# A change to a kernel

A Trainium2 kernel in Tile. Each change is traced through the code before it is run; then its result is given, and at the end why.

## The inputs

From the reference program:

~~~python
D_MODEL = 1024
BATCH = 1
SEQ = 256
DEPTH = 4
CTX_LEN = 256
GRID_W = 64
N_MIXERS = 3
N_SGU_LAYERS = (DEPTH + 2) // 3
N_RWKV_LAYERS = (DEPTH + 1) // 3
N_MLA_LAYERS = DEPTH // 3
RMS_EPS = 1e-6
SGU_WIDTH = 2 * D_MODEL
SGU_CHUNK = 128
SGU_GROUPS = 8
SGU_GROUP_W = SGU_WIDTH // SGU_GROUPS
RWKV_HEAD = 64
RWKV_WIDTH = D_MODEL
RWKV_HEADS = RWKV_WIDTH // RWKV_HEAD
RWKV_DECAY_LORA = 64
RWKV_ICLR_LORA = 64
RWKV_LN_EPS = 64e-5
RWKV_N_LERP = 6
MLA_HEADS = 16
MLA_NOPE = 128
MLA_ROPE = 64
MLA_QK_DIM = MLA_NOPE + MLA_ROPE
MLA_VDIM = 128
MLA_Q_RANK = 768
MLA_KV_RANK = 256
MLA_WIDTH = MLA_HEADS * MLA_VDIM
MLA_QBLOCK = 128
MLA_SCALE = MLA_QK_DIM ** -0.5
ROPE_BASE = 10000.0
ROPE_FREQS_PER_AXIS = MLA_ROPE // 4
kernel_name = 'hybrid_sgu_rwkv7_mla_dit_trunk'
~~~

The reference program's inputs, by name, type and shape:

~~~text
x: float32 [1, 256, 1024]
c: float32 [1, 1024]
ctx: float32 [1, 256, 1024]
c_ctx: float32 [1024]
ada_w: float32 [4, 1024, 3072]
ada_b: float32 [4, 3072]
sgu_w_in: float32 [2, 1024, 6144]
sgu_gain: float32 [2, 2048]
sgu_w_s: float32 [2, 8, 128, 128]
sgu_b_s: float32 [2, 8, 128]
sgu_w_out: float32 [2, 2048, 1024]
rwkv_mu: float32 [1, 6, 1024]
rwkv_w_in: float32 [1, 4, 1024, 1024]
rwkv_w_lora1: float32 [1, 2, 1024, 64]
rwkv_w_lora2: float32 [1, 2, 64, 1024]
rwkv_w0: float32 [1, 2, 1024]
rwkv_a_lora1: float32 [1, 2, 1024, 64]
rwkv_a_lora2: float32 [1, 2, 64, 1024]
rwkv_a0: float32 [1, 2, 1024]
rwkv_k_k: float32 [1, 1024]
rwkv_k_a: float32 [1, 1024]
rwkv_r_k: float32 [1, 16, 64]
rwkv_ln_gain: float32 [1, 1024]
rwkv_ln_bias: float32 [1, 1024]
rwkv_w_out: float32 [1, 1024, 1024]
mla_w_in: float32 [1, 1024, 3136]
mla_q_norm: float32 [1, 768]
mla_kv_norm: float32 [1, 256]
mla_w_uq: float32 [1, 768, 3072]
mla_w_ukv: float32 [1, 256, 4096]
mla_qk_gain_q: float32 [1, 192]
mla_qk_gain_k: float32 [1, 192]
mla_w_out: float32 [1, 2048, 1024]
~~~

## The kernel

This version passes the check below. Parts that the changes do not touch are left out, as marked.

~~~python
from contextlib import ExitStack
import numpy as np
import concourse.bass as bass
import concourse.tile as tile
from concourse import mybir
F32 = mybir.dt.float32
F32R = mybir.dt.float32r
AF = mybir.ActivationFunctionType
ALU = mybir.AluOpType
AX = mybir.AxisListType
PSUM = bass.MemoryType.PSUM
D = 1024
KD = 8
T = 512
RMS_EPS = 1e-6
def fm_tiles(w, kb, ob):
    n = w.shape[1] // (ob * 128)
    return np.ascontiguousarray(w.reshape(kb, 128, n, ob * 128).transpose(2, 1, 0, 3).reshape(n, 128, kb * ob * 128))
def tm_tiles(w, kc, nc=512):
    k, n = w.shape
    t = w.reshape(k // (128 * kc), kc, 128, n // nc, nc).transpose(3, 0, 2, 1, 4)
    return np.ascontiguousarray(t.reshape(-1, 128, kc * nc))
def cols(v):
    return v.reshape(-1, 128).T
def layout(inp):
    a = {k: np.asarray(v) for k, v in inp.items()}
    o = {}
# ... lines 28 to 41 stand in the diff
    for c, nm in enumerate("rkvz"):
        o["rw_" + nm] = fm_tiles(a["rwkv_w_in"][0, c], 8, 2)
    o["rw_o"] = fm_tiles(a["rwkv_w_out"][0], 8, 2)
    for nm in "wa":
        o[f"rw_{nm}1"] = fm_tiles(a[f"rwkv_{nm}_lora1"][0].transpose(1, 0, 2).reshape(D, 128), 8, 1)
        o[f"rw_{nm}2"] = a[f"rwkv_{nm}_lora2"][0].reshape(128, D)
    o["rw_vec"] = np.stack([cols(a["rwkv_mu"][0, c]) for c in range(6)]
# ... lines 49 to 52 left out
    o["masks"] = np.tile(np.concatenate([strict, incl], 1), (2, 1))
    o["bd"] = np.kron(np.eye(2, dtype=f), np.ones((64, 64), f))
    w = a["mla_w_in"][0]
    o["ml_cq"] = fm_tiles(w[:, 0:768], 8, 2)
    o["ml_ckv"] = fm_tiles(w[:, 768:1024], 8, 2)
    wr = w[:, 1024:1088]
    o["ml_kr"] = fm_tiles(np.concatenate([wr, wr], 1), 8, 1)
# ... lines 60 to 70 stand in the diff
    ti = np.arange(256)
    inv = (10000.0 ** (-np.arange(16, dtype=f) / f(16))).astype(f)
    ang = np.concatenate([(ti // 64).astype(f)[:, None] * inv, (ti % 64).astype(f)[:, None] * inv], 1)
    o["rope"] = np.stack([np.tile(fn(ang).astype(f).T, (4, 1)) for fn in (np.cos, np.sin)], 1)
    sw = np.zeros((64, 64), f)
    sw[np.arange(32) + 32, np.arange(32)] = -1.0
    sw[np.arange(32), np.arange(32) + 32] = 1.0
    o["swap"] = np.kron(np.eye(2, dtype=f), sw)
    o["ident"] = np.eye(128, dtype=f)
    o["sel2"] = (np.arange(128)[:, None] % 32 == np.arange(2)[None, :]).astype(f)
    return {k: np.ascontiguousarray(v) for k, v in o.items()}
def body(tc, I, out, upto=4, dbg=None):
# ... lines 83 to 92 stand in the diff
            return env["a"].tile(list(shape), dtype, tag="b", name=name, bufs=env["nb"])
        return env["a"].tile(list(shape), dtype, tag="a", name=name, bufs=env["na"])
# ... lines 95 to 108 stand in the diff
        t = const.tile(list(shape), F32, name=name)
        nc.sync.dma_start(out=t, in_=src)
        return t
    cond = load("cond", I["cond"], [128, KD, 2])
    xT = const.tile([128, KD, T], F32, name="xT")
    for k in range(KD):
        nc.sync.dma_start(out=xT[:, k, :], in_=I["xT"][:, k, :])
    ident = load("ident", I["ident"], [128, 128])
    sel2 = load("sel2", I["sel2"], [128, 2])
    ada_b = load("ada_b", I["ada_b"], [128, 4, 24])
    ones = const.tile([128, 128], F32, name="ones")
    nc.gpsimd.memset(ones, 1.0)
    eps = const.tile([128, 1], F32, name="eps")
    nc.gpsimd.memset(eps, RMS_EPS)
    def wload(src, n=2048):
# ... lines 124 to 131 stand in the diff
    scp = const.tile([128, KD, 32], F32, name="scp")
    nc.gpsimd.memset(scp, 0.0)
    th = small("th", [128, KD, 2])
    S.activation(th, cond, AF.Tanh, scale=0.5)
# ... lines 136 to 148 stand in the diff
                for kk in range(4):
                    k = h * 4 + kk
                    PE.matmul(pm[32 * kk:32 * kk + 32, :], scp[:, k, :], raws[h][:, kk * 512:(kk + 1) * 512],
                              start=(h == 0), stop=(h == 1), tile_position=(0, 32 * kk))
            m4 = at("m4")
            V.tensor_copy(m4, pm)
# ... lines 155 to 173 stand in the diff
        return [(c, max(t0, 256 * c), 256 * c + 256) for c in range(2) if 256 * c + 256 > t0]
# ... lines 175 to 184 stand in the diff
        r = norm_rstd(t0)
        for k in range(KD):
            h = at("h")
            V.tensor_tensor(h[:, t0:T], xT[:, k, t0:T], r[:, t0:T], ALU.mult)
            for c, a, b in segs(t0):
                S.activation(h[:, a:b], h[:, a:b], AF.Identity, scale=m[:, 8 + k, c:c + 1], bias=m[:, k, c:c + 1])
            split(h[:, t0:T], hs[k][:, :, t0:T])
    def pair(name, n=T):
        return env["a"].tile([128, 2, n], F32R, tag="p" if n == T else "a", name=name, bufs=env["npair"] if n == T else env["na"])
# ... lines 194 to 196 left out
    def mm3(p, whi, wlo, x, start, stop):
        if x.shape[2] == 256:
            PE.matmul(p, whi, x, start=start, stop=False)
            PE.matmul(p[:, 0:256], wlo, x[:, 0], start=False, stop=stop)
        else:
            PE.matmul(p, whi, x[:, 0], start=start, stop=False)
            PE.matmul(p, whi, x[:, 1], start=False, stop=False)
            PE.matmul(p, wlo, x[:, 0], start=False, stop=stop)
    def both(p, n, name="pb"):
        t = at(name, shape=(128, n))
        S.copy(t, p[:, 0:n])
# ... lines 208 to 222 stand in the diff
                                           in1=xT[:, o, t0:T], op0=ALU.mult, op1=ALU.add)
            else:
                for c, a, b in segs(t0):
                    V.scalar_tensor_tensor(out=xT[:, o, a:b], in0=p[:, a:b], scalar=m[:, 16 + o, c:c + 1],
                                           in1=xT[:, o, a:b], op0=ALU.mult, op1=ALU.add)
            if sq:
# ... lines 229 to 235 stand in the diff
        gain = load(f"sgu_gain{j}", I[f"sgu_gain{j}"], [128, 16])
        ws = env["a"].tile([128, 8, 128], F32, tag="ws", name="ws")
        nc.sync.dma_start(out=ws, in_=I[f"sgu_ws{j}"])
        bs = env["a"].tile([128, 8, 128], F32, tag="bs", name="bs")
        nc.sync.dma_start(out=bs, in_=I[f"sgu_bs{j}"])
# ... lines 241 to 247 left out
        for c in range(4):
            pv = {tb: ps("pv") for tb in tbs}
            for half in range(2):
                whi, wlo = wload(I[f"sgu_v{j}"][c * 2 + half])
                for kk in range(4):
                    k = half * 4 + kk
                    for tb in tbs:
                        sl = slice(tb * 128, tb * 128 + 128)
                        ws_ = slice(kk * 512, kk * 512 + 512)
                        PE.matmul(pv[tb], hs[k][:, 0, sl], whi[:, ws_], start=k == 0, stop=False)
                        PE.matmul(pv[tb], hs[k][:, 0, sl], wlo[:, ws_], start=False, stop=False)
                        PE.matmul(pv[tb], hs[k][:, 1, sl], whi[:, ws_], start=False, stop=k == 7)
            for tb in tbs:
                if tb % 2 == 0:
                    v2 = env["a"].tile([128, 2, T], F32, tag="p", name="v", bufs=env["npair"])
                v[c, tb] = v2[:, tb % 2, :]
# ... lines 264 to 269 stand in the diff
        for c in range(4):
            for tb in tbs:
                V.tensor_scalar(v[c, tb], v[c, tb], rs[:, tb:tb + 1], None, ALU.mult)
        sT = []
        nb = n // 128
        for g in range(8):
            pu, pz = [], []
            for nm, dst in (("u", pu), ("z", pz)):
                whi, wlo = wload(I[f"sgu_{nm}{j}"][g])
                for b in range(2):
                    p = ps("p" + nm)
                    for k in range(KD):
                        sl = slice(k * 256 + b * 128, k * 256 + b * 128 + 128)
                        mm3(p, whi[:, sl], wlo[:, sl], hs[k][:, :, t0:T], k == 0, k == 7)
                    dst.append(both(p, 256, nm) if n == 256 else p)
            for b in range(2):
# ... lines 286 to 291 left out
                tz, gu, mx = at("tz", shape=(128, n)), at("gu", shape=(128, n)), at("mx", shape=(128, n))
# ... lines 293 to 295 left out
                V.tensor_tensor(gu, gu, tz, ALU.mult)
                V.scalar_tensor_tensor(out=mx.rearrange("p (c q) -> p c q", c=nb),
                                       in0=pm[:, 0:n].rearrange("p (c q) -> p c q", c=nb), scalar=gh[:, q:q + 1],
                                       in1=bh[:, g, None, :].to_broadcast([128, nb, 128]), op0=ALU.mult, op1=ALU.add)
                V.tensor_tensor(mx, mx, gu, ALU.mult)
# ... lines 301 to 307 stand in the diff
        masks = load("masks", I["masks"], [128, 128])
        bd = load("bd", I["bd"], [128, 128])
        bdm = const.tile([128, 128], F32, name="bdm")
        V.tensor_scalar(bdm, bd, 1.0 / 64, None, ALU.mult)
        half = const.tile([128, 5, 8], F32, name="half")
        V.tensor_scalar(half[:, 0:4, :], vec[:, 6:10, :], 0.5, None, ALU.mult)
        V.tensor_scalar(half[:, 4, :], vec[:, 11, :], 0.5, None, ALU.mult)
        kab = const.tile([128, 8], F32, name="kab")
        V.tensor_scalar(kab, half[:, 4, :], -1.0, 1.0, ALU.mult, ALU.add)
        eps12 = const.tile([128, 1], F32, name="eps12")
        nc.gpsimd.memset(eps12, 1e-12)
# ... lines 319 to 332 stand in the diff
                p = hx.tile([128, 2, 258], F32, tag="hp", name="hp", bufs=8)
                nc.gpsimd.memset(p[:, :, 0:258:257], 0.0)
                t = at("t")
                V.tensor_tensor(t, xT[:, k, :], rstd, ALU.mult)
                for c in range(2):
                    S.activation(p[:, c, 1:257], t[:, c * 256:(c + 1) * 256], AF.Identity, scale=m[:, 8 + k, c:c + 1], bias=m[:, k, c:c + 1])
# ... lines 339 to 353 left out
            def proj(src, ob, n, xs, evac):
                for o in range(n):
                    if o % ob == 0:
                        hi, lo = wload(src[o // ob], 1024 * ob)
                    p = ps("pj")
                    for k in range(KD):
# ... lines 360 to 366 stand in the diff
                def f(o, p):
                    t = hx.tile([128, T], F32, tag="ev", name="ev", bufs=4)
                    if nm == "z":
                        S.activation(t, p, AF.Tanh, scale=0.5)
                        V.scalar_tensor_tensor(out=t, in0=t, scalar=1.0, in1=p, op0=ALU.add, op1=ALU.mult)
                    else:
                        S.copy(t, p)
                    spill[nm, o] = dp.tile([128, T], F32, name=f"{nm}{o}")
                    nc.sync.dma_start(out=spill[nm, o], in_=t)
                return f
            for c, nm in ((1, "k"), (0, "r"), (2, "v"), (3, "z")):
                proj(I["rw_" + nm], 2, 8, lerp(c), keep(nm))
# ... lines 379 to 385 stand in the diff
        nc.gpsimd.memset(cmask, 1.0)
        nc.gpsimd.memset(cmask[:, :, 0:1], 0.0)
        Pt = [st(f"P{i}", [128, 8, 65], 1) for i in range(2)]
        for p in Pt:
            nc.gpsimd.memset(p[:, :, 0:1], 1.0)
        Xb = [st(f"X{i}", [128, 32, 64], 1) for i in range(1)]
# ... lines 392 to 399 left out
        NF, NU = 15, 28
        def features(g, f, pr):
# ... lines 402 to 411 left out
            ko, ro, vo = fetch("k", o), fetch("r", o), fetch("v", o)
            kk = st("f", [128, T], NF)
            S.activation(kk, ko, AF.Identity, scale=vec[:, 10, o:o + 1])
            sq = st("f", [128, T], NF)
# ... lines 416 to 421 left out
            for n in range(2):
# ... lines 423 to 456 left out
                else:
                    vr = st("f", [128, T], NF)
                    S.copy(seg(vr), rev(vo, 1))
                    f["v"][lane] = vr
            V.tensor_tensor(seg(kd[0]), seg(kd[0]), rev(kd[1], 1), ALU.add)
# ... lines 462 to 468 stand in the diff
            EA, ER, BK, UV, H0 = sc
            lanes = [pr, 2 + pr]
            for i2 in range(4):
                ER[pr, i2] = st("u", [128, 2, 2, 2, 64], NU)
                UV[pr, i2] = st("u", [128, 2, 2, 2, 64], NU)
                pv = ps("pv")
# ... lines 475 to 477 left out
                for ii in range(2):
                    i = i2 * 2 + ii
                    ts = slice(i * 64, i * 64 + 64)
                    for n, l in enumerate(lanes):
                        for kind in range(2):
                            for h in range(2):
                                hs, os_ = slice(64 * h, 64 * h + 64), slice(64 - 64 * h, 128 - 64 * h)
                                src = f["BK"[kind]][l]
                                PE.matmul(pe5[h][(hs, os_)[kind], ii, n], src[hs, ts], f["AR"][l][hs, i, :, :], start=True, stop=True)
                        for h in range(2):
                            hs, os_ = slice(64 * h, 64 * h + 64), slice(64 - 64 * h, 128 - 64 * h)
# ... lines 489 to 499 left out
            for i4 in range(2):
                pt = [ps("pbk") for h in range(2)]
                pt4 = [p.rearrange("p (i n k) -> p i n k", i=4, n=2) for p in pt]
                for ii in range(4):
                    ts = slice((i4 * 4 + ii) * 64, (i4 * 4 + ii) * 64 + 64)
                    for n, l in enumerate(lanes):
                        for kind in range(2):
                            for h in range(2):
                                hs, os_ = slice(64 * h, 64 * h + 64), slice(64 - 64 * h, 128 - 64 * h)
# ... lines 509 to 514 left out
                for ii in range(4):
                    i = i4 * 4 + ii
                    for n, l in enumerate(lanes):
                        for h in range(2):
                            hs, os_ = slice(64 * h, 64 * h + 64), slice(64 - 64 * h, 128 - 64 * h)
# ... lines 520 to 522 left out
        def inverse(g, EA):
# ... lines 524 to 531 left out
            dg = Tm.rearrange("p t s -> p (t s)")[:, 0:1024:33]
# ... lines 533 to 570 left out
        def chain(g, f, sc, X):
# ... lines 572 to 574 left out
            for i in range(8):
                i2, ii = i // 2, i % 2
                for pr in range(2):
# ... lines 578 to 580 left out
                    p2 = lambda nm: ps(nm)[:, 0:128].rearrange("p (n v) -> p n v", n=2)
# ... lines 582 to 607 left out
                    py = [ps("py")[:, 0:64] for n in range(2)]
# ... lines 609 to 611 left out
                    for n, l, h, hs in heads:
                        PE.matmul(py[n][hs], uv[:, h, ii, n], er[:, h, ii, n], start=s0 is None, stop=True)
                    for n, l in enumerate(lanes):
                        S.copy(Y[:, l, i * 64:i * 64 + 64], py[n])
                    if i < 7:
                        Sst[pr] = Sn
            return Y
# ... lines 619 to 632 stand in the diff
                rsqrt_bc(sq, pq, 1.0, epsln)
                V.tensor_tensor(y, y, sq, ALU.mult)
                S.activation(y, y, AF.Identity, scale=vec[:, 13, o:o + 1], bias=vec[:, 14, o:o + 1])
                V.tensor_tensor(y, y, f["bonus"][pr], ALU.add)
# ... lines 637 to 639 left out
        for g in range(4):
            f = {"AR": [None] * 4, "B": [None] * 4, "K": [None] * 4, "PC": st("PC", [128, 4, 8], 2), "bonus": [None] * 2, "v": [None] * 4}
            sc = ([st("EA", [128, 32, 64], 2) for h in range(2)], {}, {}, {}, {})
# ... lines 643 to 646 left out
            Y = chain(g, f, sc, X)
            finish(g, f, Y)
        sstack.close()
        with phase("1o", 6, 8):
            for o in range(KD):
                t = at("s")
# ... lines 653 to 665 stand in the diff
            nc.sync.dma_start(out=rope, in_=I["rope"])
            swap = tl("swap", [128, 128], 1)
            nc.sync.dma_start(out=swap, in_=I["swap"])
# ... lines 669 to 857 stand in the diff
            store(k)
    ctx.close()
def kernel(**inputs):
    import concourse.bacc as _bacc
# ... lines 862 to 873 left out
~~~

## The check

Each version is built for the chip and then run in the instruction-level simulator with its race detector on. The run must end, and the outputs must be finite and agree with the reference within bounds. A version can fail by a data race, a semaphore race, a deadlock, NaN or inf, wrong values, a read of memory that it has not written, or a refusal by the build. The simulator fills memory that was never written with NaN and refuses most reads of bytes that still belong to an earlier tile. Tile gives a tile its slot at its first write; tiles of one tag take their slots in the order in which the code first writes them, while other ready work may be reordered; a deadlock over slots is found when the kernel is built. The race detector takes semaphore waits and drains, with what follows from them, as order. Queue order serves between TensorE's matmuls and transposes, except in the row-tile case below; on another engine it does not order a compute instruction's write after an earlier compute instruction's read, whatever the distance. It also counts as data races, when nothing orders them, two engines on one PSUM bank and 32-partition quadrant, reads included; two matmuls from different row tiles of one tiling mode into one bank and quadrant; and two Pool instructions in which different Q7 cores both read or both write the same 16 partitions, the cores being counted from each operand's start partition. A wait on an engine's compute instruction covers its earlier compute instructions. Most reads of SBUF or PSUM bytes last written under another tensor's name are refused, padding included.

## Change 1, to the kernel above

~~~diff
--- before.py
+++ after.py
@@ -28,14 +28,16 @@
     f = np.float32
     o["xT"] = np.concatenate([a["ctx"][0], a["x"][0]], 0).T.reshape(KD, 128, T).transpose(1, 0, 2)
     o["cond"] = np.stack([cols(a["c_ctx"]), cols(a["c"][0])], -1)
-    o["ada_w"] = a["ada_w"].reshape(4, KD, 128, 6, 512).transpose(0, 3, 2, 1, 4).reshape(4, 6, 128, KD * 512)
+    o["ada_w0"] = a["ada_w"][0].reshape(KD, 128, 6, 512).transpose(2, 1, 0, 3).reshape(6, 128, KD * 512)
+    o["ada_wT"] = a["ada_w"][1:4].transpose(0, 2, 1).reshape(3, 12, 2, 128, D).transpose(0, 1, 3, 2, 4).reshape(3, 12, 128, 2 * D)
+    o["condr"] = np.stack([a["c_ctx"], a["c"][0]])[None]
     o["ada_b"] = np.stack([cols(a["ada_b"][i]) for i in range(4)], 1)
     for j in range(2):
         w = a["sgu_w_in"][j]
         o[f"sgu_u{j}"] = fm_tiles(w[:, 0:2048], 8, 2)
         o[f"sgu_v{j}"] = tm_tiles(w[:, 2048:4096], 4)
         o[f"sgu_z{j}"] = fm_tiles(w[:, 4096:6144], 8, 2)
-        o[f"sgu_o{j}"] = fm_tiles(a["sgu_w_out"][j], 16, 1)
+        o[f"sgu_o{j}"] = np.concatenate([fm_tiles(a["sgu_w_out"][j][i * D:(i + 1) * D], 8, 2) for i in range(2)])
         o[f"sgu_gain{j}"] = cols(a["sgu_gain"][j])
         o[f"sgu_ws{j}"] = a["sgu_w_s"][j].transpose(2, 0, 1)
         o[f"sgu_bs{j}"] = np.broadcast_to(a["sgu_b_s"][j][None], (128, 8, 128))
@@ -60,11 +62,11 @@
     o["ml_z"] = fm_tiles(w[:, 1088:3136], 8, 2)
     uq = a["mla_w_uq"][0].reshape(768, 16, 192)
     o["ml_qn"] = fm_tiles(np.ascontiguousarray(uq[:, :, 0:128]).reshape(768, 2048), 6, 2)
-    o["ml_qr"] = fm_tiles(np.ascontiguousarray(uq[:, :, 128:192]).reshape(768, 1024), 6, 2)
+    qr = fm_tiles(np.ascontiguousarray(uq[:, :, 128:192]).reshape(768, 1024), 6, 1)
     ukv = a["mla_w_ukv"][0].reshape(256, 16, 256)
-    o["ml_kv"] = np.concatenate([fm_tiles(np.ascontiguousarray(ukv[:, :, 0:128]).reshape(256, 2048), 2, 4),
-                                 tm_tiles(np.ascontiguousarray(ukv[:, :, 128:256]).reshape(256, 2048), 2)], 2)
-    o["ml_o"] = fm_tiles(a["mla_w_out"][0], 16, 1)
+    o["ml_kv"] = np.concatenate([fm_tiles(np.ascontiguousarray(ukv[:, :, 0:128]).reshape(256, 2048), 2, 2),
+                                 tm_tiles(np.ascontiguousarray(ukv[:, :, 128:256]).reshape(256, 2048), 2, 256), qr], 2)
+    o["ml_o"] = np.concatenate([fm_tiles(a["mla_w_out"][0][i * D:(i + 1) * D], 8, 2) for i in range(2)])
     gq, gk = a["mla_qk_gain_q"][0], a["mla_qk_gain_k"][0]
     o["ml_vec"] = np.concatenate([cols(a["mla_q_norm"][0]), cols(a["mla_kv_norm"][0])]
                                  + [np.stack([g[0:128], np.tile(g[128:192], 2)], 1) for g in (gq, gk)], 1)
@@ -83,10 +85,20 @@
     nc = tc.nc
     ctx = ExitStack()
     const = ctx.enter_context(tc.tile_pool(name="const", bufs=1))
-    pp = ctx.enter_context(tc.tile_pool(name="ps", bufs=8, space=PSUM))
     V, S, PE = nc.vector, nc.scalar, nc.tensor
-    def ps(name):
-        return pp.tile([128, 512], F32, tag="ps", name=name)
+    def ps(name, tag=None):
+        tag = tag or env["ps"][0][0]
+        return env["pp"].tile([128, 512], F32, tag=tag, name=name, bufs=dict(env["ps"])[tag])
+    def pool(stack, name, **kw):
+        return stack.enter_context(tc.tile_pool(name=name, bufs=1, reuse_waits="tile", **kw))
+    def act_set(name):
+        tc.keep_in_program_order(S.preload_act_table_set(name))
+    def interleave(*flows):
+        flows = [iter(f) for f in flows]
+        while flows:
+            for f in list(flows):
+                if next(f, flows) is flows:
+                    flows.remove(f)
     env = {}
     def at(name, dtype=F32, shape=(128, 512)):
         if shape[1] <= 256 and env["nb"]:
@@ -95,14 +107,15 @@
     def small(name, shape, dtype=F32):
         return const.tile(list(shape), dtype, name=name)
     class phase:
-        def __init__(self, name, na, npair, raw=3, nb=0):
-            self.name, self.na, self.npair, self.raw = name, na, npair, raw
-            env["nb"] = nb
+        def __init__(self, name, na, npair, raw=3, nb=0, psum=(("ps", 8),)):
+            self.name = name
+            self.set = {"na": na, "npair": npair, "raw": raw, "nb": nb, "ps": psum}
         def __enter__(self):
             self.stack = ExitStack()
-            env["w"] = self.stack.enter_context(tc.tile_pool(name="w" + self.name, bufs=2))
-            env["a"] = self.stack.enter_context(tc.tile_pool(name="a" + self.name, bufs=1))
-            env["na"], env["npair"], env["raw"] = self.na, self.npair, self.raw
+            env.update(self.set)
+            env["w"] = pool(self.stack, "w" + self.name)
+            env["a"] = pool(self.stack, "a" + self.name)
+            env["pp"] = pool(self.stack, "p" + self.name, space=PSUM)
         def __exit__(self, *e):
             self.stack.close()
     def load(name, src, shape):
@@ -124,8 +137,8 @@
         wp = env["w"]
         raw = wp.tile([128, 2048], F32, tag="raw", name="raw", bufs=env["raw"])
         nc.sync.dma_start(out=raw[:, :n], in_=src)
-        hi = wp.tile([128, 2048], F32R, tag="hi", name="hi")
-        lo = wp.tile([128, 2048], F32R, tag="lo", name="lo")
+        hi = wp.tile([128, 2048], F32R, tag="hi", name="hi", bufs=2)
+        lo = wp.tile([128, 2048], F32R, tag="lo", name="lo", bufs=2)
         S.copy(hi[:, :n], raw[:, :n])
         V.tensor_tensor(lo[:, :n], raw[:, :n], hi[:, :n], ALU.subtract)
         return hi, lo
@@ -136,13 +149,13 @@
     V.scalar_tensor_tensor(out=th, in0=th, scalar=1.0, in1=cond, op0=ALU.add, op1=ALU.mult)
     V.tensor_scalar(scp[:, :, 0:2], th, 0.5, None, ALU.mult)
     mods = [const.tile([128, 24, 2], F32, name=f"mod{i}") for i in range(4)]
-    def ada(i):
+    def ada_first(chunks):
         pt = ps("adaT")
-        for n in range(6):
+        for n in chunks:
             raws = []
             for h in range(2):
                 raw = env["w"].tile([128, 2048], F32, tag="raw", name="raw", bufs=env["raw"])
-                nc.sync.dma_start(out=raw, in_=I["ada_w"][i, n, :, h * 2048:(h + 1) * 2048])
+                nc.sync.dma_start(out=raw, in_=I["ada_w0"][n, :, h * 2048:(h + 1) * 2048])
                 raws.append(raw)
             pm = ps("adap")
             for h in range(2):
@@ -155,19 +168,45 @@
             for q in range(4):
                 f = n * 4 + q
                 PE.matmul(pt[:, 2 * f:2 * f + 2], m4[:, q * 128:(q + 1) * 128], sel2, start=True, stop=True)
-        m = mods[i]
-        for c in range(2):
-            V.tensor_tensor(m[:, :, c], pt[:, 0:48].rearrange("p (f c) -> p f c", c=2)[:, :, c], ada_b[:, i, :], ALU.add)
-        V.tensor_scalar(m[:, 8:16, :], m[:, 8:16, :], 1.0, None, ALU.add)
-        return m
-    state = {"acc": None}
+            f = slice(n * 4, n * 4 + 4)
+            for c in range(2):
+                V.tensor_tensor(mods[0][:, f, c], pt[:, 0:48].rearrange("p (f c) -> p f c", c=2)[:, f, c], ada_b[:, 0, f], ALU.add)
+            if n in (2, 3):
+                V.tensor_scalar(mods[0][:, f, :], mods[0][:, f, :], 1.0, None, ALU.add)
+    def ada_rest():
+        with ExitStack() as stack:
+            p = pool(stack, "ada")
+            scb = p.tile([128, 2, D], F32, name="scb")
+            t = p.tile([128, 2, D], F32, tag="raw", name="t", bufs=2)
+            nc.sync.dma_start(out=scb, in_=I["condr"].to_broadcast([128, 2, D]))
+            S.activation(t, scb, AF.Tanh, scale=0.5)
+            V.scalar_tensor_tensor(out=t, in0=t, scalar=1.0, in1=scb, op0=ALU.add, op1=ALU.mult)
+            V.tensor_scalar(scb, t, 0.5, None, ALU.mult)
+            junk = p.tile([128, D], F32, name="junk")
+            for i in range(1, 4):
+                m = mods[i]
+                for t in range(12):
+                    raw = p.tile([128, 2, D], F32, tag="raw", name="adaw", bufs=2)
+                    nc.sync.dma_start(out=raw, in_=I["ada_wT"][i - 1, t].rearrange("p (f k) -> p f k", f=2))
+                    for f in range(2):
+                        for c in range(2):
+                            if c or (i < 3 and (i < 2 or t < 8)):
+                                V.scalar_tensor_tensor(out=junk, in0=raw[:, f, :], scalar=1.0, in1=scb[:, c, :], op0=ALU.mult,
+                                                       op1=ALU.mult, accum_out=m[:, t * 2 + f, c:c + 1])
+                    yield
+                for c in range(2):
+                    n = 24 if c or i < 2 else 16 if i < 3 else 0
+                    if n:
+                        V.tensor_tensor(m[:, 0:n, c], m[:, 0:n, c], ada_b[:, i, 0:n], ALU.add)
+                        V.tensor_scalar(m[:, 8:16, c], m[:, 8:16, c], 1.0, None, ALU.add)
+    accp = pool(ctx, "acc")
+    state = {"acc": accp.tile([128, T], F32, name="acc")}
     def sq_add(k, t0):
         n = T - t0
         if k == 0:
-            state["acc"] = at("acc")
             S.activation(state["acc"][:, t0:T], xT[:, k, t0:T], AF.Square)
         else:
-            sq = at("sq")
+            sq = accp.tile([128, T], F32, tag="sq", name="sq", bufs=2)
             S.activation(sq[:, t0:T], xT[:, k, t0:T], AF.Square)
             V.tensor_tensor(state["acc"][:, t0:T], state["acc"][:, t0:T], sq[:, t0:T], ALU.add)
     def segs(t0):
@@ -175,10 +214,10 @@
     def rsqrt_bc(dst, src, scale, bias):
         S.activation(dst, src, AF.Ln, scale=scale, bias=bias)
         S.activation(dst, dst, AF.Exp, scale=-0.5)
-    def norm_rstd(t0):
+    def norm_rstd(t0, r=None):
         p = ps("ssq")
         PE.matmul(p[:, t0:T], ones, state["acc"][:, t0:T], start=True, stop=True)
-        r = at("rstd")
+        r = at("rstd") if r is None else r
         rsqrt_bc(r[:, t0:T], p[:, t0:T], 1.0 / D, eps)
         return r
     def norm_mod(m, t0, hs):
@@ -208,15 +247,14 @@
         if n == 256:
             V.tensor_tensor(t, t, p[:, 256:512], ALU.add)
         return t
-    def out_proj(src, kb, sT, m, t0, sq=True, done=None):
-        ob = 16 // kb
+    def out_proj(src, sT, m, t0, sq=True, done=None):
         for o in range(KD):
             p = ps("op")
-            if o % ob == 0:
-                hi, lo = wload(src[o // ob])
-            for k in range(kb):
-                sl = slice((k * ob + o % ob) * 128, (k * ob + o % ob + 1) * 128)
-                mm3(p, hi[:, sl], lo[:, sl], sT[k], k == 0, k == kb - 1)
+            if o % 2 == 0:
+                hi, lo = wload(src[o // 2])
+            for k in range(8):
+                sl = slice((k * 2 + o % 2) * 128, (k * 2 + o % 2 + 1) * 128)
+                mm3(p, hi[:, sl], lo[:, sl], sT[k], k == 0, k == 7)
             if t0:
                 for c in range(2):
                     V.scalar_tensor_tensor(out=xT[:, o, t0:T], in0=p[:, c * 256:c * 256 + 256], scalar=m[:, 16 + o, 1:2],
@@ -229,7 +267,7 @@
                 sq_add(o, t0)
             if done:
                 done(o)
-    def sgu(j, m, t0, done=None):
+    def sgu(j, m, t0, done=None, mid=None):
         n = T - t0
         tbs = list(range(t0 // 128, 4))
         hs = [pair("hp") for _ in range(KD)]
@@ -264,6 +302,8 @@
                 S.activation(v[c, tb], pv[tb], AF.Gelu_apprx_tanh)
                 sq = at("vsq")
                 S.activation(sq, v[c, tb], AF.Square, accum_out=ss[:, tb, c:c + 1])
+        if mid:
+            mid()
         rs = const.tile([128, 4], F32, tag="rs", name="rs")
         V.tensor_reduce(out=rs[:, t0 // 128:], in_=ss[:, t0 // 128:, :], op=ALU.add, axis=AX.X)
         rsqrt_bc(rs[:, t0 // 128:], rs[:, t0 // 128:], 1.0 / 2048, eps)
@@ -301,7 +341,10 @@
                 s = pair("s", n)
                 split(mx, s)
                 sT.append(s)
-        out_proj(I[f"sgu_o{j}"], 16, sT, m, t0, sq=j == 0, done=done)
+            if g % 4 == 3:
+                last = g == 7
+                out_proj(I[f"sgu_o{j}"][4 * (g // 4):4 * (g // 4) + 4], sT, m, t0, sq=last and j == 0, done=done if last else None)
+                sT = []
     KAPPA2 = 0.5 * float(np.exp(-0.5))
     def rwkv(m):
         vec = load("rw_vec", I["rw_vec"], [128, 15, 8])
@@ -319,14 +362,14 @@
         epsln = const.tile([128, 1], F32, name="epsln")
         nc.gpsimd.memset(epsln, 64e-5)
         lstack = ExitStack()
-        lp = lstack.enter_context(tc.tile_pool(name="rkv", bufs=1, side="right"))
+        lp = pool(lstack, "rkv", side="right")
         wl = lp.tile([128, T], F32, name="wl")
         al = lp.tile([128, T], F32, name="al")
         dp = lstack.enter_context(tc.tile_pool(name="dram", bufs=1, space=bass.MemoryType.DRAM))
         spill = {}
         hstack = ExitStack()
         with phase("1", 5, 16):
-            hx = hstack.enter_context(tc.tile_pool(name="hx", bufs=1, side="right"))
+            hx = pool(hstack, "hx", side="right")
             hp, xx = [], []
             rstd = norm_rstd(0)
             for k in range(KD):
@@ -360,7 +403,6 @@
                         sl = slice((k * ob + o % ob) * 128, (k * ob + o % ob + 1) * 128)
                         mm3(p, hi[:, sl], lo[:, sl], xs[k], k == 0, k == KD - 1)
                     evac(o, p)
-            ada(2)
             proj(I["rw_w1"], 1, 1, lerp(4), lambda o, p: S.activation(wl, p, AF.Tanh))
             proj(I["rw_a1"], 1, 1, lerp(5), lambda o, p: S.copy(al, p))
             def keep(nm):
@@ -379,7 +421,9 @@
             hstack.close()
         sT = [None] * KD
         sstack = ExitStack()
-        sp = sstack.enter_context(tc.tile_pool(name="scan", bufs=1))
+        sp = pool(sstack, "scan")
+        env["ps"] = (("ps", 8),)
+        env["pp"] = pool(sstack, "pscan", space=PSUM)
         def st(tag, shape, bufs, dtype=F32):
             return sp.tile(list(shape), dtype, tag=tag, name=tag, bufs=bufs)
         cmask = st("cmask", [128, 8, 64], 1)
@@ -462,7 +506,7 @@
             V.scalar_tensor_tensor(out=kd[0], in0=kd[0], scalar=vec[:, 12, o:o + 1], in1=ro, op0=ALU.mult, op1=ALU.mult)
             p = ps("bon")
             PE.matmul(p, bd, kd[0], start=True, stop=True)
-            b = st("bonus", [128, T], 4)
+            b = st("bonus", [128, T], 2)
             V.tensor_tensor(b, p, vo, ALU.mult)
             f["bonus"][pr] = b
         def scores(f, sc, pr):
@@ -619,14 +663,14 @@
         def finish(g, f, Y):
             for pr in range(2):
                 o = g * 2 + pr
-                z = st("fin", [128, T], 4)
+                z = st("fin", [128, T], 3)
                 nc.sync.dma_start(out=z, in_=spill["z", o])
-                y = st("fin", [128, T], 4)
+                y = st("fin", [128, T], 3)
                 V.tensor_tensor(seg(y), seg(Y[:, pr, :]), rev(Y[:, 2 + pr, :], 1), ALU.add)
                 pm = ps("pmean")
                 PE.matmul(pm, bdm, y, start=True, stop=True)
                 V.tensor_tensor(y, y, pm, ALU.subtract)
-                sq = st("fin", [128, T], 4)
+                sq = st("fin", [128, T], 3)
                 S.activation(sq, y, AF.Square)
                 pq = ps("pvar")
                 PE.matmul(pq, bdm, sq, start=True, stop=True)
@@ -653,13 +697,14 @@
                 nc.sync.dma_start(out=t, in_=spill["s", o])
                 sT[o] = pair("s")
                 split(t, sT[o])
-            out_proj(I["rw_o"], 8, sT, m, 0)
+            out_proj(I["rw_o"], sT, m, 0)
         lstack.close()
     def mla(m):
-        with phase("2", 6, 1, 2, 17):
+        with phase("2", 0, 0, 2, psum=(("pA", 4), ("pB", 4))):
             ep = env["a"]
             def tl(tag, shape, bufs, dtype=F32):
                 return ep.tile(list(shape), dtype, tag=tag, name=tag, bufs=bufs)
+            q256 = [128, 256]
             vec = tl("vec", [128, 12], 1)
             nc.sync.dma_start(out=vec, in_=I["ml_vec"])
             rope = tl("rope", [128, 2, 256], 1)
@@ -669,189 +714,221 @@
             lsc = tl("lsc", [128, 1], 1)
             nc.gpsimd.memset(lsc, float(-0.5 * np.log(192.0)))
             X = slice(256, 512)
-            hs = [[tl("hs", [128, 2, 256], 24, F32R) for _ in range(KD)] for c in range(2)]
-            hx = hs[1]
-            r = norm_rstd(0)
+            hs = [[None] * KD for c in range(2)]
+            r = norm_rstd(0, tl("lt", [128, T], 3))
+            act_set("exp_and_others")
             for k in range(KD):
-                h = at("h")
+                h = tl("lt", [128, T], 3)
                 V.tensor_tensor(h, xT[:, k, :], r, ALU.mult)
-                for c, a, b in segs(0):
+                for c, a, b in segs(0)[::-1]:
+                    hs[c][k] = tl("hx" if c else "s", [128, 2, 256], 8 if c else 16, F32R)
                     S.activation(h[:, a:b], h[:, a:b], AF.Identity, scale=m[:, 8 + k, c:c + 1], bias=m[:, k, c:c + 1])
                     split(h[:, a:b], hs[c][k])
-            def fm2(w, ob, o):
-                t = at("fm2")
-                for c in range(2):
-                    p = ps("fm")
-                    for k in range(KD):
-                        sl = slice((k * ob + o) * 128, (k * ob + o + 1) * 128)
-                        mm3(p, w[0][:, sl], w[1][:, sl], hs[c][k], k == 0, k == KD - 1)
-                    tc_ = t[:, c * 256:c * 256 + 256]
-                    S.copy(tc_, p[:, 0:256])
-                    V.tensor_tensor(tc_, tc_, p[:, 256:512], ALU.add)
-                return t
-            def fm(w, ob, o, xs, n):
-                p = ps("fm")
+            hx = hs[1]
+            def mm256(w, ob, o, xs, dst):
+                p = ps("fm", "pA")
                 for k, x in enumerate(xs):
                     sl = slice((k * ob + o) * 128, (k * ob + o + 1) * 128)
                     mm3(p, w[0][:, sl], w[1][:, sl], x, k == 0, k == len(xs) - 1)
-                return both(p, n, "fm")
-            def latent(blocks, g0, width, n):
+                S.copy(dst, p[:, 0:256])
+                V.tensor_tensor(dst, dst, p[:, 256:512], ALU.add)
+            def latent(blocks, g0, width, n, tag):
                 acc = None
                 for b in blocks:
-                    sq = at("lsq", shape=(128, n))
+                    sq = tl("lt", [128, T], 3)[:, 0:n]
                     S.activation(sq, b, AF.Square)
                     if acc is None:
                         acc = sq
                     else:
                         V.tensor_tensor(acc, acc, sq, ALU.add)
-                p = ps("lss")
+                p = ps("lss", "pB")
                 PE.matmul(p[:, 0:n], ones, acc, start=True, stop=True)
-                r = at("lr", shape=(128, n))
+                r = tl("e", [128, T], 2)[:, 0:n]
                 rsqrt_bc(r, p[:, 0:n], 1.0 / width, eps)
                 res = []
                 for i, b in enumerate(blocks):
                     V.scalar_tensor_tensor(out=b, in0=b, scalar=vec[:, g0 + i:g0 + i + 1], in1=r, op0=ALU.mult, op1=ALU.mult)
-                    x = tl("lat%d" % n, [128, 2, n], len(blocks), F32R)
+                    x = tl(tag, [128, 2, n], len(blocks), F32R)
                     split(b, x)
                     res.append(x)
                 return res
+            zs = []
+            for t in range(8):
+                w = wload(I["ml_z"][t])
+                for o in range(2):
+                    z = tl("z", q256, 16)
+                    mm256(w, 2, o, hx, z)
+                    tz = tl("t1", q256, 5)
+                    S.activation(tz, z, AF.Tanh, scale=0.5)
+                    V.scalar_tensor_tensor(out=z, in0=tz, scalar=1.0, in1=z, op0=ALU.add, op1=ALU.mult)
+                    zs.append(z)
+            act_set("natural_log_exp_and_others")
+            cq = []
+            for t in range(3):
+                w = wload(I["ml_cq"][t])
+                for o in range(2):
+                    if o == 0:
+                        cv = tl("v", [128, 2, 256], 4)
+                    cq.append(cv[:, o])
+                    mm256(w, 2, o, hx, cq[-1])
             w = wload(I["ml_ckv"][0])
-            ckv = latent([fm2(w, 2, o) for o in range(2)], 6, 256, T)
+            ckv = []
+            for o in range(2):
+                ckv.append(tl("s", [128, T], 16))
+                for c in range(2):
+                    mm256(w, 2, o, hs[c], ckv[-1][:, c * 256:c * 256 + 256])
             w = wload(I["ml_kr"][0], 1024)
-            kr = fm2(w, 1, 0)
-            krs = tl("krs", [128, T], 1)
-            S.activation(krs, kr, AF.Square)
+            kr = tl("s", [128, T], 16)
+            for c in range(2):
+                mm256(w, 1, 0, hs[c], kr[:, c * 256:c * 256 + 256])
+            cq = latent(cq, 0, 768, 256, "cq")
+            ckv = latent(ckv, 6, 256, T, "ckv")
+            krs = tl("krs", [64, T], 1)
+            S.activation(krs, kr[0:64], AF.Square)
             krg = tl("krg", [128, T], 1)
             S.activation(krg, kr, AF.Identity, scale=vec[:, 11:12])
             def rotate(dst, src):
-                p = ps("sw")
+                p = ps("sw", "pA")
                 PE.matmul(p[:, 0:256], swap, src, start=True, stop=True)
-                t = at("rot", shape=(128, 256))
+                t = tl("t1", q256, 5)
                 V.tensor_tensor(t, p[:, 0:256], rope[:, 1], ALU.mult)
                 V.tensor_tensor(dst, src, rope[:, 0], ALU.mult)
                 V.tensor_tensor(dst, dst, t, ALU.add)
-            krr = at("krr", shape=(128, 256))
+            krr = tl("t1", q256, 5)
             rotate(krr, krg[:, X])
             V.tensor_copy(krg[:, X], krr)
-            cq = []
-            for t in range(3):
-                w = wload(I["ml_cq"][t])
-                cq += [fm(w, 2, o, hx, 256) for o in range(2)]
-            cq = latent(cq, 0, 768, 256)
-            sT = []
-            for c in range(4):
-                w = wload(I["ml_kv"][c])
-                vv = []
+            def project(g, d):
+                w = wload(I["ml_kv"][g], 1792)
+                kss, d["kn"], kraw = [], [], []
+                d["krh"] = tl("hx", [128, T], 8)
+                for hh in range(2):
+                    p = ps("kn", "pA")
+                    for k in range(2):
+                        sl = slice(k * 256 + hh * 128, k * 256 + hh * 128 + 128)
+                        mm3(p, w[0][:, sl], w[1][:, sl], ckv[k], k == 0, k == 1)
+                    t = tl("hx", [128, T], 8)
+                    S.copy(t, p)
+                    sq = tl("lt", [128, T], 3)
+                    S.activation(sq, t, AF.Square)
+                    V.tensor_tensor(sq[0:64], sq[0:64], krs, ALU.add)
+                    p = ps("kss", "pA")
+                    PE.matmul(p, ones, sq, start=True, stop=True)
+                    kss.append(p)
+                    kraw.append(t)
+                    yield
+                d["v"] = []
                 for tb in range(4):
-                    p = ps("pv")
+                    if tb % 2 == 0:
+                        p = ps("pv", "pA")
+                        t = tl("v", [128, 2, 256], 4)
                     for k in range(2):
-                        sl, ws = slice(tb * 128, tb * 128 + 128), slice(1024 + k * 512, 1536 + k * 512)
-                        PE.matmul(p, ckv[k][:, 0, sl], w[0][:, ws], start=k == 0, stop=False)
-                        PE.matmul(p, ckv[k][:, 0, sl], w[1][:, ws], start=False, stop=False)
-                        PE.matmul(p, ckv[k][:, 1, sl], w[0][:, ws], start=False, stop=k == 1)
-                    t = tl("v", [128, 512], 5)
-                    S.copy(t, p)
-                    vv.append(t)
-                kn, krh = [], []
-                for hh in range(4):
-                    hf = slice(64 * (hh % 2), 64 * (hh % 2) + 64)
-                    p = ps("kn")
-                    for k in range(2):
-                        sl = slice(k * 512 + hh * 128, k * 512 + hh * 128 + 128)
-                        mm3(p, w[0][:, sl], w[1][:, sl], ckv[k], k == 0, k == 1)
-                    sq = at("ksq")
-                    S.activation(sq, p, AF.Square)
-                    V.tensor_tensor(sq[0:64], sq[0:64], krs[0:64], ALU.add)
-                    p2 = ps("kss")
-                    PE.matmul(p2, ones, sq, start=True, stop=True)
-                    r = at("kr")
-                    rsqrt_bc(r, p2, 1.0 / 192, eps)
-                    t = tl("kn", [128, T], 5)
-                    V.scalar_tensor_tensor(out=t, in0=p, scalar=vec[:, 10:11], in1=r, op0=ALU.mult, op1=ALU.mult)
-                    kn.append(t)
-                    if hh % 2 == 0:
-                        krh.append(tl("krh", [128, T], 3))
-                    V.tensor_tensor(krh[-1][hf], krg[hf], r[hf], ALU.mult)
-                wr = wload(I["ml_qr"][c], 1536)
-                qr, qo, qrs = [], [], []
-                for i in range(2):
-                    t = fm(wr, 2, i, cq, 256)
-                    sq = at("qrs", shape=(128, 256))
+                        sl, ws = slice(tb * 128, tb * 128 + 128), slice(512 + k * 256, 768 + k * 256)
+                        pp_ = p[:, (tb % 2) * 256:(tb % 2) * 256 + 256]
+                        PE.matmul(pp_, ckv[k][:, 0, sl], w[0][:, ws], start=k == 0, stop=False)
+                        PE.matmul(pp_, ckv[k][:, 0, sl], w[1][:, ws], start=False, stop=False)
+                        PE.matmul(pp_, ckv[k][:, 1, sl], w[0][:, ws], start=False, stop=k == 1)
+                    if tb % 2:
+                        S.copy(t.rearrange("p a b -> p (a b)"), p)
+                        yield
+                    d["v"].append(t[:, tb % 2])
+                for hh in range(2):
+                    hf = slice(64 * hh, 64 * hh + 64)
+                    r = tl("lt", [128, T], 3)
+                    rsqrt_bc(r, kss[hh], 1.0 / 192, eps)
+                    V.scalar_tensor_tensor(out=kraw[hh], in0=kraw[hh], scalar=vec[:, 10:11], in1=r, op0=ALU.mult, op1=ALU.mult)
+                    d["kn"].append(kraw[hh])
+                    V.tensor_tensor(d["krh"][hf], krg[hf], r[hf], ALU.mult)
+                    yield
+                qo, ro, qrs = tl("qo", q256, 2), tl("qr", q256, 2), tl("t1", q256, 5)
+                wq = (w[0][:, 1024:1792], w[1][:, 1024:1792])
+                mm256(wq, 1, 0, cq, qo)
+                S.activation(qrs, qo, AF.Square)
+                S.activation(qo, qo, AF.Identity, scale=vec[:, 9:10])
+                yield
+                rotate(ro, qo)
+                d["qo"], d["qr"], d["qn"] = qo, ro, []
+                yield
+                w = wload(I["ml_qn"][g], 1536)
+                pq = ps("qss", "pA")
+                for hh in range(2):
+                    hf = slice(64 * hh, 64 * hh + 64)
+                    t = tl("qn", q256, 4)
+                    mm256(w, 2, hh, cq, t)
+                    sq = tl("t1", q256, 5)
                     S.activation(sq, t, AF.Square)
-                    S.activation(t, t, AF.Identity, scale=vec[:, 9:10])
-                    ro = at("qro", shape=(128, 256))
-                    rotate(ro, t)
-                    qr.append(ro)
-                    qo.append(t)
-                    qrs.append(sq)
-                qn = []
-                pq = ps("qss")
-                for hh in range(4):
-                    hf = slice(64 * (hh % 2), 64 * (hh % 2) + 64)
-                    if hh % 2 == 0:
-                        w = wload(I["ml_qn"][c * 2 + hh // 2], 1536)
-                    t = fm(w, 2, hh % 2, cq, 256)
-                    sq = at("qsq", shape=(128, 256))
-                    S.activation(sq, t, AF.Square)
-                    V.tensor_tensor(sq[hf], sq[hf], qrs[hh // 2][hf], ALU.add)
+                    V.tensor_tensor(sq[hf], sq[hf], qrs[hf], ALU.add)
                     for qb in range(2):
                         PE.matmul(pq[:, hh * 2 + qb:hh * 2 + qb + 1], sq[:, qb * 128:qb * 128 + 128], ones[:, 0:1], start=True, stop=True)
                     S.activation(t, t, AF.Identity, scale=vec[:, 8:9])
-                    qn.append(t)
-                rq = tl("rq", [128, 8], 2)
-                S.activation(rq, pq[:, 0:8], AF.Ln, scale=1.0 / 192, bias=eps)
+                    d["qn"].append(t)
+                    yield
+                rq = tl("rq", [128, 4], 2)
+                S.activation(rq, pq[:, 0:4], AF.Ln, scale=1.0 / 192, bias=eps)
                 S.activation(rq, rq, AF.Exp, scale=-0.5, bias=lsc)
-                for hh in range(4):
-                    hf = slice(64 * (hh % 2), 64 * (hh % 2) + 64)
-                    if hh % 2 == 0:
-                        w = wload(I["ml_z"][c * 2 + hh // 2])
-                    z = fm(w, 2, hh % 2, hx, 256)
-                    tz = at("tz", shape=(128, 256))
-                    S.activation(tz, z, AF.Tanh, scale=0.5)
-                    V.scalar_tensor_tensor(out=z, in0=tz, scalar=1.0, in1=z, op0=ALU.add, op1=ALU.mult)
+                d["rq"] = rq
+                yield
+            sT = []
+            def attend(g, d):
+                rq = d["rq"]
+                for hh in range(2):
+                    hf = slice(64 * hh, 64 * hh + 64)
                     pT = tl("pT", [128, 4, 256], 2)
+                    pt = []
                     for qb in range(2):
                         qs = slice(qb * 128, qb * 128 + 128)
                         j = hh * 2 + qb
-                        p = ps("sc")
-                        PE.matmul(p, qn[hh][:, qs], kn[hh], start=True, stop=False)
-                        PE.matmul(p[:, 0:256], qo[hh // 2][hf, qs], krh[hh // 2][hf, 0:256], start=False, stop=False)
-                        PE.matmul(p[:, 256:512], qr[hh // 2][hf, qs], krh[hh // 2][hf, 256:512], start=False, stop=True)
+                        p = ps("sc", "pB")
+                        PE.matmul(p, d["qn"][hh][:, qs], d["kn"][hh], start=True, stop=False)
+                        PE.matmul(p[:, 0:256], d["qo"][hf, qs], d["krh"][hf, 0:256], start=False, stop=False)
+                        PE.matmul(p[:, 256:512], d["qr"][hf, qs], d["krh"][hf, 256:512], start=False, stop=True)
                         sm = tl("sm", [128, 4], 4)
                         V.tensor_reduce(out=sm[:, 0:1], in_=p, op=ALU.max, axis=AX.X)
                         V.scalar_tensor_tensor(out=sm[:, 1:2], in0=sm[:, 0:1], scalar=-1.0, in1=rq[:, j:j + 1], op0=ALU.mult, op1=ALU.mult)
-                        e = at("e")
+                        e = tl("e", [128, T], 2)
                         S.activation(e, p, AF.Exp, scale=rq[:, j:j + 1], bias=sm[:, 1:2], accum_out=sm[:, 2:3])
                         V.reciprocal(sm[:, 3:4], sm[:, 2:3])
-                        dg = at("dg", shape=(128, 128))
+                        dg = tl("dg", [128, 128], 3)
                         V.tensor_scalar(dg, ident, sm[:, 3:4], None, ALU.mult)
-                        pt = ps("pT")
+                        pt.append((e, dg, qs))
+                        yield
+                    for e, dg, qs in pt:
+                        p = ps("pT", "pB")
                         for kb in range(4):
-                            PE.matmul(pt[:, kb * 128:kb * 128 + 128], e[:, kb * 128:kb * 128 + 128], dg, start=True, stop=True)
-                        S.copy(pT[:, :, qs], pt.rearrange("p (k q) -> p k q", k=4))
-                    po = ps("po")
+                            PE.matmul(p[:, kb * 128:kb * 128 + 128], e[:, kb * 128:kb * 128 + 128], dg, start=True, stop=True)
+                        S.copy(pT[:, :, qs], p.rearrange("p (k q) -> p k q", k=4))
+                        yield
+                    po = ps("po", "pB")
                     for kb in range(4):
-                        PE.matmul(po[:, 0:256], vv[kb][:, hh * 128:hh * 128 + 128], pT[:, kb, :], start=kb == 0, stop=kb == 3)
+                        PE.matmul(po[:, 0:256], d["v"][kb][:, hh * 128:hh * 128 + 128], pT[:, kb, :], start=kb == 0, stop=kb == 3)
+                    z = zs[g * 2 + hh]
                     V.scalar_tensor_tensor(out=z, in0=z, scalar=0.5, in1=po[:, 0:256], op0=ALU.mult, op1=ALU.mult)
-                    s = tl("hs", [128, 2, 256], 24, F32R)
+                    s = tl("s", [128, 2, 256], 16, F32R)
                     split(z, s)
                     sT.append(s)
-            ada(3)
-            out_proj(I["ml_o"], 16, sT, m, 256)
+                    yield
+            nxt = {}
+            interleave(project(0, nxt))
+            for g in range(8):
+                cur, nxt = nxt, {}
+                interleave(attend(g, cur), project(g + 1, nxt) if g < 7 else ())
+            act_set("natural_log_exp_and_others")
+            out_proj(I["ml_o"][0:4], sT[0:8], m, 256, sq=False)
+            out_proj(I["ml_o"][4:8], sT[8:16], m, 256)
     def store(o):
         nc.sync.dma_start(out=out[:, o, :], in_=xT[:, o, T - out.shape[2]:T])
-    with phase("0", 8, 26):
+    with phase("0", 4, 20, 2):
         for k in range(KD):
             sq_add(k, 0)
-        ada(0)
-        sgu(0, mods[0], 0)
-        ada(1)
+        ada_first((0, 2, 1, 3))
+        sgu(0, mods[0], 0, mid=lambda: ada_first((4, 5)))
+        for _ in ada_rest():
+            pass
     if upto >= 1:
         rwkv(mods[1])
     if upto >= 2:
         mla(mods[2])
     if upto >= 3:
-        with phase("3", 30, 12):
+        with phase("3", 24, 12):
             sgu(1, mods[3], 256, done=store)
     else:
         for k in range(KD):
~~~

### Trace

1. Hunks in order.
- Layout: `ada_w` becomes `ada_w0` [6,128,4096], `ada_wT` [3,12,128,2048] and `condr` [1,2,1024]. `sgu_o` and `ml_o` become two K halves. `ml_kv` packs nope-K, V and q-rope into 1792 columns.
- Helpers: PSUM pools per phase with tags; `act_set`, `interleave`, `pool`; `raw`, `hi` and `lo` depths.
- `ada` is split into `ada_first` (PE) and `ada_rest` (Vector, accumulator output). `acc` and `sq` move to pool `acc`.
- `out_proj` takes eight k blocks; `sgu` calls it at g=3 and g=7 and gains `mid`.
- Scan: `bonus` 4→2, `fin` 4→3, own PSUM pool.
- `mla` is rewritten with pA/pB and generators. Phase arguments change.

2. Weight packing.
- `fm_tiles(...,2,2)` on 256×2048 gives n=8, width 512. `tm_tiles(...,2,256)` gives 8×128×512. `qr` with kb=6, ob=1 gives 8×128×768. The sum is 1792, matching `wload(I["ml_kv"][g], 1792)`.
- The reads are `k * 256 + hh * 128`, `512 + k * 256` and `1024:1792`. For g=7 the heads are 14 and 15 in all three parts.
- `sgu_o` half i has four tiles of 8×2×128=2048 columns; `src[o // 2]` and `(k * 2 + o % 2) * 128` match. Correct.

3. `ada_rest`: is the column right, and is everything read also written?
- Row t*256+f*128+p of the transposed weight lands at `m[:, t * 2 + f, c:c + 1]`; t=11, f=1 gives 23.
- The input is 0.5·(tanh+1)·c, as in `scp`.
- For i=2, c=0 only t<8 runs (columns 0..15), and n=16 limits the bias add. For i=3, c=0 is never written.
- MLA reads `m[:, 8 + k, c:c + 1]` and `m[:, k, c:c + 1]` for both c, and the gate only as `m[:, 16 + o, 1:2]`. Phase 3 has t0=256, so `segs` returns c=1 only. No unwritten modulation is read.
- `raw` has two slots, `t` being the first holder; its last reader precedes the second `adaw`. No cycle. `np.stack` needs a flat `c_ctx`; `cols(a["c_ctx"])` beside `cols(a["c"][0])` suggests it but does not prove it.

4. `ada_first`: chunks 0,2,1,3 fill columns 0..15, and +1 applies to chunks 2 and 3, columns 8..15. `mid` fills 16..23 before g=3's `out_proj` reads the gate. `raw` has two slots and both halves are live at once; the next chunk waits for matmuls already issued. Each `start=True` transpose clears bits in the `pt` bank, not data, as the Trainium skill's PSUM page says, and finished columns are never accumulated onto again. Tile orders the Vector reads of `pt` against later PE writes to that bank.

5. Tag `p` in phase 0 has 20 slots. Does it deadlock?
- `hs` holds 8 to g=7 and `v` holds two tiles per c, freed after g=2c+1 (512 channels per c, 256 per g).
- g=0 ends at 8+8+2=18. g=1 ends its writes at 8+8+4=20. g=2: 8+6+6=20.
- g=3, b=0 wants the seventh `s`: 8+6+7=21, over 20. The slot must come from v[1], whose last reader is the mixing matmul of g=3, b=1, later in code.
- Does that matmul depend on the blocked `s`? It needs `v`, `ws` and a PSUM slot. pu, pz (four), pm b0 and pm b1 make six of eight, and pm b1 follows pm b0 in its tag. The blocked split is not its input, so PE can run ahead. It frees both v[1] tiles: 8+4+8=20, exactly full.
- Lines 286 to 291 are left out, so that the matmul has no other input is read only from its consumer. At g=4 the eight `s` are released by an earlier `out_proj`; g=7 needs 18. No cycle shown, but there is no spare slot.

6. Tag `a` in phase 0 has four: `tz`, `gu`, `mx` live, `acc` gone; `rstd` plus `h` during the norm. Phase 3: `p` is 8+4=12; `a` holds at most 8 `s`, four `both` results and three temporaries of 24.

7. Halved `out_proj`: `xT` receives gate·p1 and then gate·p2; `hs` was made earlier, so the first addition disturbs nothing. `sq` and `done` apply only to the last half, so `acc` and the store see final values.

8. MLA buffers.
- `s`: 8 hs[0], 2 ckv, 1 kr = 11, all dead before `sT` needs 16.
- `hx`: 8, then three per group (two kn, one krh), two groups in flight = 6.
- `lt` three: r with two h; acc with two sq. `e` two: both qb, released by the pT matmuls. `v` 4, `qn` 4, `qo`/`qr` 2 and `rq` 2 hold two groups.
- pA: kn0, kss0, kn1, kss1, then pv reuses the freed kn slots, and kss is read before fm. pB: two sc, two pT, then po. Attention and projection do not share a tag, so no cross-flow cycle appears.

9. MLA values and legality.
- `krs` is [64,T] and meets `sq[0:64]`. `kraw` is squared before its gain; `qo` and `qn` likewise.
- `d["v"]` is appended with tb 0..3. The two V groups in one bank run one after the other, so the second's bit clearing harms nothing.
- The score bank takes one full-row matmul and two at the same `hf` row tile; no two different row tiles of one tiling mode meet there.
- Each Vector instruction has at most one PSUM input, e.g. `in1=po[:, 0:256]`. `mm256` adds both halves, including hi·lo.
- `interleave` ends on its sentinel; `()` is empty for g=7.

10. Space in MLA. Weights: 3×16384=49152. Tiles: vec/rope/swap/lsc 2656, hx 16384, s 32768, lt 6144, z 16384, t1 5120, v 8192, cq 12288, ckv 8192, krs/krg 4096, qo/qr 4096, qn 4096, rq 64, pT 8192, sm 128, e 4096, dg 1536: 134432. Pool `acc` 6144; visible constants about 22272. The total is near 212000 against about 208 KiB. It fits by about 1 KB; unseen constants could consume it. Scan: −4096 −2048 +6144 = 0. Phase 0: weights −8192, `a` −32768, plus 28672 and 6144; it shrinks.

11. Scan: `bonus` needs two per g, released by `finish(g)` before g+1's; `fin` holds z, y, sq. Both fit. `env["pp"]` is renewed before the scan's `ps` calls.

12. Weighing: nothing certain was found. The riskiest change is the full `p` tag at g=3, closed by the independent b=1 mixing matmul. Next come MLA space and the builder options `reuse_waits` and `keep_in_program_order`. The riskiest new access is `mods[2]`/`mods[3]`, partly unwritten; `0:n` with `segs` closes it. The forecast is a pass, with a refusal or slot deadlock as the main alternatives.

Verdict before the run: it passes the check (chance of passing: 77 in 100).

### Result

The version passed the check.

## Why change 1 passed

A near version read memory that it had not written, or went out of bounds:

~~~text
RuntimeError: Attempt to read data for sbuf tensor mod0_85 (id: 15) accessed memory that's uninitialized
~~~

From that version to this one:

~~~diff
--- before.py
+++ after.py
@@ -268,5 +268,5 @@
             if done:
                 done(o)
-    def sgu(j, m, t0, done=None):
+    def sgu(j, m, t0, done=None, mid=None):
         n = T - t0
         tbs = list(range(t0 // 128, 4))
@@ -303,4 +303,6 @@
                 sq = at("vsq")
                 S.activation(sq, v[c, tb], AF.Square, accum_out=ss[:, tb, c:c + 1])
+        if mid:
+            mid()
         rs = const.tile([128, 4], F32, tag="rs", name="rs")
         V.tensor_reduce(out=rs[:, t0 // 128:], in_=ss[:, t0 // 128:, :], op=ALU.add, axis=AX.X)
@@ -919,6 +921,5 @@
             sq_add(k, 0)
         ada_first((0, 2, 1, 3))
-        sgu(0, mods[0], 0)
-        ada_first((4, 5))
+        sgu(0, mods[0], 0, mid=lambda: ada_first((4, 5)))
         for _ in ada_rest():
             pass
~~~

The easiest break is the gate part of `mods[0]`. `ada_first((0, 2, 1, 3))` writes only columns 0 to 15 of its 24, since chunk n fills `slice(n * 4, n * 4 + 4)`. The gates, columns 16 to 23, are read in `out_proj` as `m[:, 16 + o, c:c + 1]`, and this is called inside `sgu`, at `g % 4 == 3`, for g=3 and g=7.

The line that keeps it right is `mid()`, placed after the V loop and before the g loop. With `mid=lambda: ada_first((4, 5))` it writes columns 16 to 23 before the g=3 call is issued in code.

The near version ran `ada_first((4, 5))` after `sgu(0, mods[0], 0)` had returned. Both `out_proj` calls then preceded the writes in program order, and Tile takes dependencies from that order, so nothing made the gate reads wait for a later write. The message names `mod0_85` as uninitialized. It does not name the reader. The two versions differ only in this placement, which decides when columns 16 to 23 are written, and in the printed code the gate operand of `out_proj` is the only reader of those columns.

The rule comes from the message and the stated check: SBUF that was never written may as a rule not be read as a Vector operand.

On a chip. No chip run of this version is shown, and a pass in the simulator leaves that open.

The trace in hindsight. Step 4 decided it: "`mid` fills 16..23 before g=3's `out_proj` reads the gate". That is the place where the near version failed. Step 12 ranked other places as riskier, the `p` tag and `mods[2]`/`mods[3]`.

The recounts agree: 134432 bytes of MLA tiles, near 212000 in all against about 208 KiB, and 20 `p` slots at g=3.

Step 5 rested on left-out lines 286 to 291, step 10 on unseen constants, and step 3 on the guess that `c_ctx` is flat. The pass settles that the version builds without a slot deadlock or a lack of space, and that `condr`, `reuse_waits` and `keep_in_program_order` are accepted here.

To carry over. When a change computes a tensor in parts or moves its consumer earlier, list which columns each part writes, and check that every reading call, those nested in a helper included, comes after the part that writes its columns in code order.
